# A change to a kernel

A Trainium2 kernel in Tile. Each change is traced through the code before it is run; then its result is given, and at the end why.

## The inputs

From the reference program:

~~~python
D_MODEL = 1024
BATCH = 1
SEQ = 512
DEPTH = 2
DEC_BATCH = 8
DEC_SEQ = 4
PAST_LEN = 512
PAGE_SIZE = 128
N_MIXERS = 2
N_ATTN_LAYERS = (DEPTH + 1) // 2
N_RET_LAYERS = DEPTH // 2
ATT_HEADS = 8
ATT_KV_HEADS = 2
ATT_HEAD_DIM = D_MODEL // ATT_HEADS
ATT_GROUP = ATT_HEADS // ATT_KV_HEADS
IDX_HEADS = 4
IDX_DIM = 64
TOPK_MAX = 256
Q_BLOCK = 128
ATT_SPLITS = (ATT_HEADS * ATT_HEAD_DIM, ATT_KV_HEADS * ATT_HEAD_DIM, ATT_KV_HEADS * ATT_HEAD_DIM,
              IDX_HEADS * IDX_DIM, IDX_DIM, IDX_HEADS)
ATT_IN_DIM = sum(ATT_SPLITS)
NUM_BUCKETS = 32
MAX_DISTANCE = 128
RET_HEADS = D_MODEL // 256
RET_KEY_DIM = D_MODEL // RET_HEADS
RET_VAL_DIM = 2 * RET_KEY_DIM
RET_CHUNK = 128
RET_IN_DIM = 2 * RET_HEADS * RET_KEY_DIM + 2 * RET_HEADS * RET_VAL_DIM
D_FF = 4 * D_MODEL
EPS = 1e-6
kernel_name = "dsa_retention_hybrid_step"
F32 = jnp.float32
_drawn_inputs = setup_inputs
def setup_inputs(seed: int = 0) -> dict:
    key = jax.random.key(seed)
    ks = jax.random.split(key, 20)
    n_pages = PAST_LEN // PAGE_SIZE
    n_used = DEC_BATCH * n_pages
    n_phys = n_used + n_used // 4
    nrm = lambda kk, shape, s: jax.random.normal(kk, shape, F32) * s
    page_table = jax.random.permutation(ks[0], n_phys)[:n_used].reshape(DEC_BATCH, n_pages).astype(jnp.int32)
    return {
        "x_prompt": nrm(ks[1], (BATCH, SEQ, D_MODEL), 1.0),
        "x_sample": nrm(ks[2], (DEC_BATCH, DEC_SEQ, D_MODEL), 1.0),
        "cache_k": nrm(ks[3], (N_ATTN_LAYERS, n_phys, PAGE_SIZE, ATT_KV_HEADS, ATT_HEAD_DIM), 1.0),
        "cache_v": nrm(ks[4], (N_ATTN_LAYERS, n_phys, PAGE_SIZE, ATT_KV_HEADS, ATT_HEAD_DIM), 1.0),
        "cache_kidx": nrm(ks[5], (N_ATTN_LAYERS, n_phys, PAGE_SIZE, IDX_DIM), 1.0),
        "state_ret": nrm(ks[6], (N_RET_LAYERS, DEC_BATCH, RET_HEADS, RET_KEY_DIM, RET_VAL_DIM), 0.1),
        "page_table": page_table,
        "rel_bias": nrm(ks[7], (NUM_BUCKETS, ATT_HEADS), 0.3),
        "ln_mix": 1.0 + nrm(ks[8], (DEPTH, D_MODEL), 0.01),
        "ln_mlp": 1.0 + nrm(ks[9], (DEPTH, D_MODEL), 0.01),
        "att_w_in": nrm(ks[10], (N_ATTN_LAYERS, D_MODEL, ATT_IN_DIM), D_MODEL ** -0.5),
        "att_q_gain": 1.0 + nrm(ks[11], (N_ATTN_LAYERS, ATT_HEAD_DIM), 0.01),
        "att_k_gain": 1.0 + nrm(ks[12], (N_ATTN_LAYERS, ATT_HEAD_DIM), 0.01),
        "att_w_out": nrm(ks[13], (N_ATTN_LAYERS, ATT_HEADS * ATT_HEAD_DIM, D_MODEL), (ATT_HEADS * ATT_HEAD_DIM) ** -0.5),
        "ret_w_in": nrm(ks[14], (N_RET_LAYERS, D_MODEL, RET_IN_DIM), D_MODEL ** -0.5),
        "ret_w_out": nrm(ks[15], (N_RET_LAYERS, RET_HEADS * RET_VAL_DIM, D_MODEL), (RET_HEADS * RET_VAL_DIM) ** -0.5),
        "mlp_w_in": nrm(ks[16], (DEPTH, D_MODEL, D_FF), D_MODEL ** -0.5),
        "mlp_w_out": nrm(ks[17], (DEPTH, D_FF, D_MODEL), D_FF ** -0.5),
    }
def setup_inputs(seed=0):
    import zlib
    import numpy as np
    out = dict(_drawn_inputs(seed))
    spreads = {}
    factors = {'ln_mlp': 4.383, 'att_q_gain': 8.0, 'att_k_gain': 6.089}
    for name, (base, spread) in spreads.items():
        noise = np.random.default_rng([zlib.crc32(name.encode()), seed]).standard_normal(out[name].shape)
        drawn = base * np.exp(spread * noise) if base else spread * noise
        out[name] = __import__('jax').numpy.asarray(drawn.astype(out[name].dtype))
    for name, factor in factors.items():
        out[name] = (out[name] * factor).astype(out[name].dtype)
    return out
~~~

## The kernel

This version passes the check below. Parts that the changes do not touch are left out, as marked.

~~~python
import math
from contextlib import ExitStack, contextmanager
import numpy as np
import concourse.bass as bass
import concourse.tile as tile
from concourse import mybir
from concourse._compat import with_exitstack
from concourse.masks import make_identity
import concourse._compat as _compat
def _warn_once_fixed(msg, *args, **kwargs):
    kwargs.pop("level", None)
_compat.warn_once_per_call_stack = _warn_once_fixed
# ... lines 13 to 18 left out
FT = mybir.dt.float32
# ... lines 20 to 23 left out
OP = mybir.AluOpType
# ... lines 25 to 29 left out
NS = NB * TS
T = SP + NS
# ... lines 32 to 120 left out
def decoder_step(ctx, tc, x_prompt, x_sample, cache_k, cache_v, cache_kidx, state_ret, page_table,
# ... lines 122 to 126 left out
    V, A, G, PE, SY = nc.vector, nc.scalar, nc.gpsimd, nc.tensor, nc.sync
    base = ctx.enter_context(tc.tile_pool(name="base", bufs=1))
    wp = ctx.enter_context(tc.tile_pool(name="wp", bufs=2))
    tmp = ctx.enter_context(tc.tile_pool(name="tmp", bufs=2))
    dram = ctx.enter_context(tc.tile_pool(name="dram", bufs=1, space=bass.MemoryType.DRAM))
    PS = {}
    psum = ctx.enter_context(tc.tile_pool(name="psum", bufs=2, space=bass.MemoryType.PSUM))
    def ps_mm():
        return psum.tile([128, 2, 512], FT, name="mm", tag="mm")
    def ps_a():
        return psum.tile([128, 512], FT, name="pa", tag="pa")
    def ps_b():
        return psum.tile([128, 512], FT, name="pb", tag="pb")
# ... lines 140 to 152 left out
    def open_operands(first, hs):
        if first:
            xc = ctx.enter_context(tc.tile_pool(name="xc", bufs=28, side="right"))
            PS["xs"] = (xc, "xs", 28)
        st = ExitStack()
        PS["fast"] = st.enter_context(tc.tile_pool(name="fast", bufs=1, side="right"))
        PS["hs"] = hs
        return st
    def halves(ps, rows=slice(0, 128)):
        return ps[rows, :, :HALF] if len(ps.shape) == 3 else two(ps[rows])
    def two(ap):
        return ap.rearrange("p (c n) -> p c n", c=2)
# ... lines 165 to 175 left out
    follow, side, held = [], [], []
# ... lines 177 to 184 left out
    def finish(evac, i, ps):
        g = evac(i, ps)
        if g is not None:
            next(g)
            follow.append(g)
# ... lines 190 to 198 left out
    def tick():
        more()
        release()
        for s in side:
# ... lines 203 to 207 left out
    def drain(first, other=(), share=1.0):
        spent = since = 0.0
        while first:
            gens = other if other and spent > 0 else first
            try:
                t = next(gens[0])
                spent += t if gens is first else -t / share
# ... lines 215 to 221 left out
    xsp = inputs.enter_context(tc.tile_pool(name="xsp", bufs=16, side="right"))
# ... lines 223 to 231 left out
    for c in range(4):
        xin.append([hs_tile(FT)[:, :512].rearrange("p (b d) -> p b d", b=2) for _ in range(2)])
# ... lines 234 to 236 left out
        if c % 2 == 0:
            xin_s.append(hs_tile(FT)[:NS, :512])
            SY.dma_start(xin_s[-1], x_sample[:, :, 256 * c:256 * (c + 2)].rearrange("b t d -> (b t) d"))
    ident = base.tile([128, 128], FT, name="ident")
    make_identity(nc, ident)
    ones = base.tile([128, 128], FT, name="ones")
    G.memset(ones, 1.0)
    warm = base.tile([1, 1], FT, name="warm")
    A.activation(warm, ones[:1, :1], AF.Square)
    xT = [base.tile([128, T], FT, name=f"x{k}") for k in range(KT)]
    XS = [None] * KT
    acc = base.tile([128, TP], FT, name="acc")
    G.memset(acc, 0.0)
    gains = base.tile([128, 34], FT, name="gains")
    RB = base.tile([128, T], FT, name="RB")
    v1 = base.tile([128, 8], FT, name="v1")
    cr = base.tile([128, NCR], FT, name="cr")
    ca = ap.tile([128, NCA - NCR], FT, name="ca")
    ptab = base.tile([1, NB * NPG], I32, name="ptab")
    def cst(name, rows=128):
        lo, hi = _CA[name]
        return cr[:rows, lo:hi] if hi <= NCR else ca[:rows, lo - NCR:hi - NCR]
    def rsqrt(x, w):
        y, a = w
        V.tensor_scalar(y.bitcast(I32), x.bitcast(I32), 1, None, op0=OP.logical_shift_right)
        V.tensor_scalar(y.bitcast(I32), y.bitcast(I32), -1.0, 1597463007.0, op0=OP.mult, op1=OP.add)
        for _ in range(3):
            V.tensor_tensor(a, y, y, op=OP.mult)
# ... lines 265 to 272 stand in the diff
        for i, src in enumerate(srcs):
            for j in range(4):
                PE.matmul(ps[32 * j:32 * (j + 1), :QT], ones[:, :32], src[:, QT * j:QT * (j + 1)],
                          start=(i == 0), stop=(i == len(srcs) - 1), skip_group_check=True, tile_position=(0, 32 * j))
        w = tmp.tile([128, T], FT, name="rw", tag="sq").rearrange("p (i n) -> p i n", i=4)
        V.tensor_scalar(w[:, 0], ps[:, :QT], 1.0 / n, EPS, op0=OP.mult, op1=OP.add)
        return rsqrt(w[:, 0], (w[:, 1], w[:, 2]))
    def spread_rows(r, dst):
        pp = ps_a(), ps_b()
        for j in range(4):
            PE.matmul(pp[j // 2][:, QT * (j % 2):QT * (j % 2 + 1)], ident[:, 32 * j:32 * j + 1].to_broadcast([128, 128]), r,
                      start=True, stop=True)
        A.activation(dst[:, :HALF], pp[0][:, :HALF], AF.Copy)
        V.tensor_copy(dst[:, HALF:], pp[1][:, :HALF])
    def token_sums(src):
        ps = ps_b()
        for b in range(5):
            PE.matmul(ps[:, b:b + 1], src[:, 128 * b:128 * (b + 1)], ones[:, 0:1], start=True, stop=True)
        return ps
    def spread(r):
        pa, pb = ps_a(), ps_b()
        for b in range(4):
            PE.matmul(pa[:, 128 * b:128 * (b + 1)], r[:, b:b + 1].to_broadcast([128, 128]), ident, start=True, stop=True)
# ... lines 296 to 311 stand in the diff
        else:
            spread_rows(r, RB)
        norm["pending"] = False
# ... lines 315 to 321 stand in the diff
        xh, xl = XS[k] = (xs_tile(), xs_tile())
        g = gains[:, gi * 8 + k:gi * 8 + k + 1]
        A.activation(xh, xT[k], AF.Identity, scale=g)
        V.scalar_tensor_tensor(xl, xT[k], g, xh.bitcast(FT), op0=OP.mult, op1=OP.subtract)
        square_x(k, KT if gi == 0 else KT - 2)
    late = []
    def square_x(k, n=KT - 2):
        sq = tmp.tile([128, T], FT, name="sq")
        A.activation(sq, xT[k], AF.Square)
        if k >= n:
            late.append(sq)
        elif k == 0:
            G.tensor_copy(acc[:, :T], sq)
        else:
            G.tensor_tensor(acc[:, :T], sq, acc[:, :T], op=OP.add)
    XC = [{} for _ in range(KT // 2)]
    XP = [None] * KT
    def take_pair(k, gi):
        g = gains[:, gi * 8 + k:gi * 8 + k + 1]
        lo, hi = slice(0, HALF), slice(HALF, T)
        def split(h, l, x):
            A.activation(h, x, AF.Identity, scale=g)
            V.scalar_tensor_tensor(l, x, g, h.bitcast(FT), op0=OP.mult, op1=OP.subtract)
        if k % 2 == 0:
            a, b = xs_tile(), hs_tile()
# ... lines 347 to 355 left out
    def combine(i, gi):
        lo, hi = slice(0, HALF), slice(HALF, T)
        x0, x1 = hs_tile(FT), hs_tile(FT)
        for k, x in ((2 * i, x0), (2 * i + 1, x1)):
            A.activation(x, xT[k], AF.Identity, scale=gains[:, gi * 8 + k:gi * 8 + k + 1])
# ... lines 361 to 367 left out
        for src, names in ((t, ("t3", "t4")), (n, ("n1", "n2"))):
            h, l = xs_tile(), xs_tile()
            split_into(h, l, src)
            XC[i].update({names[0]: (h[:, lo], l[:, lo]), names[1]: (h[:, hi], l[:, hi])})
            yield 0.8
    def split_w(view, eng):
# ... lines 374 to 378 left out
        A.activation(h, view, AF.Copy)
        eng.tensor_tensor(l, view, h.bitcast(FT), op=OP.subtract)
        return h, l
    def block(src, k0, nk, c0, cols, xs, evac, m=128, eng=None):
        raw = {}
        def view():
            if "v" not in raw:
                t = raw_tile()
                raw["v"] = t[:, :nk * cols].rearrange("p (k c) -> p k c", k=nk)
                SY.dma_start(raw["v"], src[128 * k0:128 * (k0 + nk), c0:c0 + cols]
# ... lines 389 to 391 left out
        def unit(u):
            got = {}
            def split():
                got["w"] = split_w(view()[:, :, m * per * u:m * per * (u + 1)], eng or V)
                yield nk * per * m / 128 * 0.75
            def parts():
                xx = xs() if callable(xs) else xs
                for t in range(per):
                    yield from tile_of(got["w"], xx, t, m, evac, per * u + t)
            return dict(load=view, split=split, parts=parts, rest=lambda: [])
        return [unit(u) for u in range(cols // (m * per))]
    def tile_of(hl, xs, t, m, evac, i):
        ps = ps_mm()
        n = len(xs)
        for k in range(n):
            xh, xl = xs[k]
            for w, xx in ((hl[0], (xh, xl)), (hl[1], (xh,))):
                for x in xx:
                    for c in range(2):
                        PE.matmul(ps[:m, c, :HALF], w[:, k, m * t:m * (t + 1)],
                                  x[c] if isinstance(x, tuple) else x[:, HALF * c:HALF * (c + 1)],
                                  start=(k == 0 and w is hl[0] and x is xh),
                                  stop=(k == n - 1 and w is hl[1]))
            if k % 2:
                if k == n - 1:
                    if norm["pending"]:
                        z = PS["main"].tile([128, T], FT, name="early", tag=PS["early"][0], bufs=PS["early"][1])
                        A.activation(two(z), halves(ps), AF.Copy)
                        ps = z
                    held.append((evac, i, ps))
                    release()
                yield 1.5
    def fast_block(src, c0, evac):
        got, W = {}, {}
        def view():
            if "v" not in got:
                got["v"] = raw_tile().rearrange("p (k c) -> p k c", k=8)
                SY.dma_start(got["v"], src[:, c0:c0 + 256].rearrange("(k p) c -> p k c", p=128))
            return got["v"]
        def split():
            fp = PS["fast"]
            v = view().rearrange("p (i j) (f c) -> p i j f c", j=2, f=2)
            a11, a21, a12, a22 = (v[:, :, j, f, :] for j in range(2) for f in range(2))
            def part(name, a):
                W[name] = [fp.tile([128, 4, 128], FR, name=n, tag=n, bufs=b) for n, b in (("sh", 6), ("sl", 5))]
                split_into(*W[name], a)
            def add(a, b):
                t = fp.tile([128, 4, 128], FT, name="ss", tag="ss", bufs=3)
                V.tensor_tensor(t, a, b, op=OP.add)
                return t
            part("a11", a11)
            yield 1.5
            part("s3", add(a11, a21))
            yield 1.5
            s1 = add(a21, a22)
# ... lines 447 to 457 left out
        def product(ps, w, x, first=False):
# ... lines 459 to 464 left out
        lo, hi = slice(0, HALF), slice(HALF, T)
        def parts():
            ps = got["ps"] = ps_mm()
# ... lines 468 to 470 left out
            A.activation(r0[:, lo], P, AF.Copy)
            yield 1.5
            product(N, "s3", "t3", True)
            A.activation(r1[:, hi], N, AF.Copy, scale=-1.0)
            yield 1.5
            product(P, "s2", "n2")
            A.activation(r1[:, lo], P, AF.Copy, scale=-1.0)
            yield 1.5
            Q = ps_a()[:, :HALF]
# ... lines 480 to 497 left out
    def run(units):
        ahead, after = [], []
        lead = 0.0
        todo = iter(range(len(units)))
        def prepare():
            nonlocal lead
            while lead < 9.0:
                if not ahead:
                    i = next(todo, None)
                    if i is None:
                        return
                    for u in units[i:i + 3]:
                        u["load"]()
                    ahead.append(units[i]["split"]())
                try:
                    lead += next(ahead[0])
                except StopIteration:
                    ahead.pop(0)
        for u in units:
            u.get("before", int)()
            prepare()
            for n, t in enumerate(u["parts"]()):
                lead -= t
                tick()
                if n % 2 and after:
                    after.pop(0)()
                    lead -= 1.5
                    tick()
                prepare()
            after += u["rest"]()
        for f in after:
            f()
            tick()
    def dense8(src, c0, cols, evac, m=128, eng=None):
        return block(src, 0, 8, c0, cols, XS, evac, m, eng)
    def dense4(src, k0, xs, evac, eng=None):
        return block(src, k0, 4, 0, 512, xs, evac, eng=eng) + \
            block(src, k0, 4, 512, 512, xs, lambda m, ps: evac(m + 4, ps), eng=eng)
    def add_to_x(done=None):
        def evac(m, ps):
            V.tensor_tensor(two(xT[m]), halves(ps), two(xT[m]), op=OP.add)
            if done:
                return done(m)
        return evac
    def split_into(dst_h, dst_l, src):
        A.activation(dst_h, src, AF.Copy)
        V.tensor_tensor(dst_l, src, dst_h.bitcast(FT), op=OP.subtract)
    if True:
        w_in = att_w_in[0]
        pg = ps_a()
        PE.transpose(pg[:, :34], grow, ident[:34, :34])
        V.tensor_copy(gains, pg[:, :34])
        for k in range(KT):
            ps = ps_mm()
            for b in range(4):
                src = xin[k // 2][b // 2][:, b % 2, 128 * (k % 2):128 * (k % 2 + 1)]
                PE.transpose(ps[:, 0, 128 * b:128 * (b + 1)], src, ident)
            PE.transpose(ps[:, 1, :NS], xin_s[k // 4][:, 128 * (k % 4):128 * (k % 4 + 1)], ident[:NS, :NS])
            V.tensor_copy(xT[k][:, :SP], ps[:, 0, :])
            V.tensor_copy(xT[k][:, SP:], ps[:, 1, :NS])
            take_x(k, 0)
# ... lines 559 to 565 stand in the diff
            rb = ap.tile([32, HEADS], FT, name="rb")
            SY.dma_start(rb, rel_bias)
            for c, (lo, hi) in enumerate(((0, 512), (512, NBK))):
                n = hi - lo
                oh = ap.tile([128, 1280], FT, name="oh", tag="P", bufs=3)[:32, :1024].rearrange("p (a n) -> p a n", a=2)
                SY.dma_start(oh[:, :, :n], c_bkt[:, :, lo:hi])
                yield 0.1
                pbk = ps_a()
                PE.matmul(pbk[:8, :n], rb, oh[:, 0, :n], start=True, stop=True)
                brow = ap.tile([8, 512], FT, name="brow", tag="KT", bufs=5)
                V.tensor_tensor(brow[:, :n], pbk[:8, :n], oh[:8, 1, :n], op=OP.add)
                SY.dma_start(brow_s[:, lo:hi], brow[:, :n])
                yield 0.5
        def repeat_bias():
            SY.dma_start(brow_d, brow_s[:, None, :].to_broadcast([HEADS, 128, NBK]))
            yield 0.1
        qiT = [hs_tile(FT) for _ in range(2)]
        kw = hs_tile(FT)[:68]
        kiT = hs_tile(FT)
        kitok = ap.tile([128, 5, 68], FT, name="kitok")
        SC, ready = {}, set()
        nmask = ap.tile([128, 1152], BF, name="nmask")
        qis = ap.tile([128, 2, 4, 32], FT, name="qis")
        G.memset(qis, 0.0)
# ... lines 590 to 595 stand in the diff
                PE.matmul(pq[:, :NS], cst("seldup")[r], qiT[i][r, SP:], start=True, stop=True)
                hi = 2 * i + s
                V.tensor_copy(qis[:, :, :, 4 * hi:4 * hi + 4],
                              pq[:, :NS].rearrange("p (g j t) -> p g j t", g=2, j=4))
        def ev_kw(i, ps):
            V.tensor_tensor(two(kw), halves(ps, slice(0, 68)), two(RB[:68]), op=OP.mult)
            yield
            for c, (lo, hi) in enumerate(((0, 512), (512, T))):
                ps = ps_a()
                PE.matmul(ps[:, :hi - lo], cst("seldup", 64), kw[:64, lo:hi], start=True, stop=True)
                A.activation(kiT[:, lo:hi], ps[:, :hi - lo], AF.Copy)
            ps = ps_b()
            for b in range(5):
                n = 128 if b < 4 else NS
                PE.transpose(ps[:n, 68 * b:68 * (b + 1)], kw[:, 128 * b:128 * b + n], ident[:68, :68])
            A.activation(kitok[:, :4, :], ps[:, :272].rearrange("p (b d) -> p b d", b=4), AF.Copy)
# ... lines 612 to 620 stand in the diff
            for hi in range(4):
                r0 = 64 * (hi % 2)
                ps = ps_a()
                PE.matmul(ps[:, :W], qiT[hi // 2][r0:r0 + 64, 128 * blk:128 * (blk + 1)],
                          kiT[r0:r0 + 64, :W], start=True, stop=True)
                rl = ap.tile([128, 1280], FT, name="rl", tag="P", bufs=3)[:, :W]
                A.activation(rl, ps[:, :W], AF.Relu)
                wi = kitok[:, blk, 64 + hi:65 + hi]
                if hi == 0:
                    V.tensor_scalar(sc, rl, wi, None, op0=OP.mult)
                else:
                    V.scalar_tensor_tensor(sc, rl, wi, sc, op0=OP.mult, op1=OP.add)
                yield W / 600
            V.tensor_tensor(sc[:, W - 128:], sc[:, W - 128:], cst("upto"), op=OP.min)
            ready.add(blk)
        def select(blk):
            m8 = ap.tile([128, 8], FT, name=f"m8{blk}")
            W = 128 * (blk + 1)
            while blk not in ready:
                yield 0.5
            sc = SC[blk]
            for _ in range(TOPK // 8):
                with background():
                    V.max(out=m8, in_=sc)
                    V.match_replace(out=sc, in_to_replace=m8, in_values=sc, imm_value=TAKEN)
                yield W / 480
            o = BLK_OFF[blk] - 128
# ... lines 648 to 655 left out
        def load_kidx():
            kid["t"] = raw_tile().rearrange("p (b n d) -> p b n d", b=NB, n=NPG)
            for j in range(NB * NPG):
                r = SY.value_load(ptab[0:1, j:j + 1], min_val=0, max_val=cache_k.shape[1] - 1)
                pages.append(r)
# ... lines 661 to 664 left out
        def sample_scores():
            while len(ready) < 3:
                yield 0.5
            for gr in range(2):
                ps = ps_b()
                PE.matmul(ps[:, :4], ei[:, gr, :], kitok[:NS, 4, 64:68], start=True, stop=True)
                wj = tmp.tile([128, 4], FT, name="wj")
                wc = tmp.tile([128, 1], FT, name="wc")
# ... lines 673 to 677 left out
            for gr in range(2):
                kis = []
                for j in range(4):
# ... lines 681 to 685 left out
                    if j % 2 == 0:
                        kis.append(hs_tile(FT)[:, :512].rearrange("p (i n) -> p i n", i=2))
                    A.activation(kis[-1][:, j % 2, :], ps[:, :256], AF.Copy)
                    yield 0.2
                pi = ps_mm()
                for n in range(NPG):
                    r = slice(64 * (n % 2), 64 * (n % 2) + 64)
# ... lines 693 to 702 left out
                rls.append(rl)
                yield 1.0
            pscore = ps_mm()
# ... lines 706 to 720 left out
            for _ in range(TOPK_S // 8):
                with background():
                    V.max(out=s8, in_=ss[:, :T])
                    V.match_replace(out=ss[:, :T], in_to_replace=s8, in_values=ss[:, :T], imm_value=TAKEN)
                yield 1.3
            V.max(out=s8, in_=ss[:, :T])
            V.memset(s8[:, TOPK_S % 8:], DUMMY)
            V.match_replace(out=ss, in_to_replace=s8, in_values=ss, imm_value=TAKEN)
            V.tensor_scalar(nsel, ss[:, :T], PRESENT, None, op0=OP.is_gt)
            yield 1.6
        kT = [ap.tile([128, T], FT, name=f"kT{g}") for g in range(KVH)]
        ve = ap.tile([128, 5], FT, name="ve")
        vtok = ap.tile([128, 5, 256], FT, name="vtok")
        def head_norm(ps, gain, out):
            z = hs_tile(FT)
            A.activation(two(z), halves(ps), AF.Copy)
            A.activation(acc[:, :T], z, AF.Square)
            yield
            s = token_sums(acc)
            vv = tmp.tile([128, 8], FT, name="vv")
            V.scalar_tensor_tensor(vv[:, :5], s[:, :5], 1.0 / 128, ve[:, :5], op0=OP.mult, op1=OP.add)
            r = rsqrt_columns(vv[:, :5], 5)
            for _ in range(16):
                yield
# ... lines 745 to 757 stand in the diff
            yield from head_norm(ps, gains[:, 33:34], kT[g])
            yield
            ktok = ap.tile([128, 5, 128], FT, name="ktok", tag="ktok")
            to_tokens(kT[g], ktok)
            SY.dma_start(k_prompt[0, 0, :, g, :].rearrange("(b p) d -> p b d", p=128), ktok[:, :4, :])
# ... lines 763 to 771 stand in the diff
        gq = ap.tile([128, 1], FT, name="gq")
        V.tensor_scalar(gq, gains[:, 32:33], 128.0 ** -0.5, None, op0=OP.mult)
        Qs = []
        for g in range(KVH):
            t = ap.tile([128, 2, 4, HEADS, TS], FT, name=f"Qs{g}")
            G.memset(t, 0.0)
            Qs.append(t)
        qT = {}
        qv = ap.tile([128, 4, 5], FT, name="qv")
        G.memset(qv, 1.0)
        qw = ap.tile([128, 4, 5], FT, name="qw")
        SQ = [None] * 4
        QR = [None] * 2
        def ev_q(h, ps):
            q = qT[h] = hs_tile(FT)
            sq = SQ[h % 4] = hs_tile(FT)
            A.activation(two(sq), halves(ps), AF.Square)
            A.activation(two(q), halves(ps), AF.Identity, scale=gq)
            yield
            if h % 4 == 3:
                g = h // 4
                yield
                pa, pb = ps_a(), ps_b()
                for lo, hi, pp in ((0, SP, pa), (SP, T, pb)):
                    for i in range(4):
# ... lines 797 to 799 left out
                A.activation(rows[:, :SP], pa, AF.Copy)
                V.tensor_copy(rows[:, SP:], pb[:, :NS])
                yield
                pa, pb = ps_a(), ps_b()
                for b in range(4):
                    PE.transpose(pa[:, 128 * b:128 * (b + 1)], rows[:, 128 * b:128 * (b + 1)], ident)
                PE.transpose(pb[:NS, :128], rows[:, SP:], ident)
                V.scalar_tensor_tensor(qv[:, :, :4], pa.rearrange("p (b h d) -> p h b d", b=4, h=4)[:, :, :, 0], 1.0 / 128,
                                       ve[:, None, :4].to_broadcast([128, 4, 4]), op0=OP.mult, op1=OP.add)
                V.scalar_tensor_tensor(qv[:NS, :, 4], pb[:NS, :128].rearrange("p (h d) -> p h d", h=4)[:, :, 0], 1.0 / 128,
                                       ve[:NS, 4:5].to_broadcast([NS, 4]), op0=OP.mult, op1=OP.add)
                r = ap.tile([128, 4, 5], FT, name=f"qr{g}")
                rsqrt(qv.rearrange("p h b -> p (h b)"), [t.rearrange("p h b -> p (h b)") for t in (r, qw)])
# ... lines 813 to 821 left out
                pq = ps_b()
                PE.matmul(pq[:, :128], ones[:NS, :], dq.rearrange("p h n -> p (h n)"), start=True, stop=True)
                for i in range(4):
                    V.tensor_tensor(Qs[g][:, :, :, 4 * g + i, :],
                                    qT[4 * g + i][:, SP:].rearrange("p (g j t) -> p g j t", g=2, j=4),
                                    pq[:, 32 * i:32 * (i + 1)].rearrange("p (g j t) -> p g j t", g=2, j=4), op=OP.mult)
                ready.add(f"queries{g}")
        OS = {}
        def prompt_heads(hs):
            H = {}
            def masks(h):
                s = H[h] = {}
                s["strip"] = ap.tile([128, 512], FT, name="strip", bufs=2)
                SY.dma_start(s["strip"], bass.AP(tensor=brow_d.tensor, offset=brow_d.offset + h * 128 * NBK + 131,
                                                 ap=[[NBK - 1, 128], [1, 512]]))
                P = ap.tile([128, 1280], FT, name="P", tag="P", bufs=3)
                s["P"] = [P[:, BLK_OFF[blk]:BLK_OFF[blk] + 128 * (blk + 1)] for blk in range(4)]
                for blk in (3, 2, 1, 0):
                    ri = QR[h // 4][1][:, h % 4, blk:blk + 1]
                    if blk > 1:
                        A.activation(s["P"][blk], s["strip"][:, 384 - 128 * blk:], AF.Identity, scale=ri)
                    else:
                        G.tensor_scalar(s["P"][blk], s["strip"][:, 384 - 128 * blk:], ri, 1.0, op0=OP.mult, op1=OP.mult)
                    if blk:
                        o = BLK_OFF[blk] - 128
                        G.tensor_tensor(s["P"][blk], s["P"][blk], nmask[:, o:o + 128 * (blk + 1)], op=OP.add)
            def softmax(h):
                s = H[h]
# ... lines 850 to 860 stand in the diff
                    V.scalar_tensor_tensor(mx[:, c], mx[:, c], -1.0, r[:, c], op0=OP.mult, op1=OP.mult)
                    A.activation(P, P, AF.Exp, bias=mx[:, c], scale=r[:, c], accum_out=sm[:, c])
                    V.reciprocal(sm[:, c], sm[:, c])
                    V.tensor_scalar(P, P, sm[:, c], None, op0=OP.mult)
                    yield 0.22 * (blk + 1)
            def values(h):
                s = H[h]
                PT = []
                for j in range(4):
                    n = 128 * (4 - j)
                    ps = ps_b()
                    for blk in range(j, 4):
                        PE.transpose(ps[:, 128 * (blk - j):128 * (blk - j + 1)],
                                     s["P"][blk][:, 128 * j:128 * (j + 1)], ident)
                    t = ap.tile([128, n], FT, name=f"PT{j}", tag="KT", bufs=5)
                    if j % 2:
                        V.tensor_copy(t, ps[:, :n])
                    else:
                        A.activation(t, ps[:, :n], AF.Copy)
                    PT.append(t)
                    yield 0.06 * (4 - j)
                po = ps_a()
                for j in range(4):
                    PE.matmul(po[:, 128 * j:], vtok[:, j, 128 * (h // 4):128 * (h // 4 + 1)], PT[j],
                              start=(j == 0), stop=(j == 3))
# ... lines 886 to 915 left out
        def sample_group(gr):
            K = [gather(cache_k, 4 * gr), gather(cache_k, 4 * gr + 2)]
            Ps = ap.tile([128, T], FT, name="Ps")
            pm = ps_mm()
            for c in range(2):
                PE.matmul(pm[:, c, :HALF], el[:, gr, :], nsel[:, HALF * c:HALF * (c + 1)], start=True, stop=True)
            nb = tmp.tile([128, NS], FT, name="nb")
# ... lines 923 to 925 left out
            V.scalar_tensor_tensor(Ps[:, :HALF], pm[:, 0, :HALF], NEG, bs[:, :HALF], op0=OP.mult, op1=OP.add)
            V.scalar_tensor_tensor(Ps[:, HALF:SP], pm[:, 1, :SP - HALF], NEG, bs[:, HALF:SP], op0=OP.mult, op1=OP.add)
            V.scalar_tensor_tensor(Ps[:, SP:], pm[:, 1, SP - HALF:HALF], NEG, nb, op0=OP.mult, op1=OP.add)
            yield 0.4
            pl = ps_mm()
            for g in range(KVH):
                kts = []
                for j in range(4):
# ... lines 934 to 939 left out
                    else:
                        A.activation(t, ps, AF.Copy)
                    kts.append(t)
# ... lines 943 to 953 left out
            mx = tmp.tile([128, 1], FT, name="mxs")
            sm = tmp.tile([128, 1], FT, name="sms")
            V.tensor_tensor_reduce(out=two(Ps), in0=halves(pl), in1=two(Ps), scale=1.0, scalar=CAUSAL,
                                   op0=OP.add, op1=OP.max, accum_out=mx)
            V.tensor_scalar(mx, mx, -1.0, None, op0=OP.mult)
            A.activation(Ps, Ps, AF.Exp, bias=mx, scale=1.0, accum_out=sm)
# ... lines 960 to 969 left out
            A.activation(PTs[:, :SP], pt, AF.Copy)
# ... lines 971 to 978 left out
                for n in range(NPG) for j in (3, 2, 1, 0)])
            PE.matmul(po[:, :256], PTn, vtok[:NS, 4, :], start=False, stop=True, skip_group_check=True)
            ot = ap.tile([128, 256], FT, name="ot")
            A.activation(ot, po[:, :256], AF.Copy)
            yield 2.5
            pt = ps_b()
            for g in range(KVH):
                PE.transpose(pt[:, 128 * g:128 * (g + 1)], ot[:, 128 * g:128 * (g + 1)], ident)
            for g in range(KVH):
                V.tensor_copy(osT[:, 4 * g:4 * g + 4, 4 * gr:4 * gr + 4, :].rearrange("p h j t -> p j h t"),
                              pt[:, 128 * g:128 * (g + 1)].rearrange("p (j h t) -> p j h t", j=4, h=HEADS)
                              [:, :, 4 * g:4 * g + 4, :])
            yield 0.2
        def sample_into(h):
            s = osT[:, h].rearrange("p b t -> p (b t)")
            split_into(OS[h][0][:, SP:], OS[h][1][:, SP:], s)
        ranks = [scores(3), scores(2), scores(1)]
        early = [make_bias(), load_kidx(), repeat_bias()]
        deferred = [sample_scores()]
        picks = [select(3), select(2), select(1)]
        heads = [prompt_heads(range(4)), prompt_heads(range(4, 8))]
        def queries(g):
            units = []
            for c in range(2):
# ... lines 1003 to 1009 stand in the diff
        for w in (early, deferred, picks):
            drain(w)
        load_bs()
        side.append([[sample_select()], 1.3, 0.0])
        side.append([heads[:1], 0.9, 0.0])
        run(queries(1))
        heads[:1] = side.pop()[0]
        drain(side.pop()[0])
        drain([sample_group(0), sample_group(1)], heads, 1.0)
        for h in range(4):
            sample_into(h)
        side.append([heads, 1.6, 0.0])
        run(dense4(att_w_out[0], 0, lambda: [OS[i] for i in range(4)], add_to_x()))
        settle()
        side.clear()
        drain(heads)
        for h in range(4, 8):
            sample_into(h)
        stage.close()
        inputs.close()
        fast = open_operands(True, PS["hs"])
        run(dense4(att_w_out[0], 4, lambda: [OS[4 + i] for i in range(4)], add_to_x(lambda m: take_pair(m, 2))))
    def mlp(l, done):
        with ExitStack() as st:
# ... lines 1034 to 1036 left out
            def hidden(c, r):
# ... lines 1038 to 1040 left out
                H[c].append((hh, hl))
            def ev_first(i, ps):
                r = mp.tile([128, T], FT, name="r", tag="r", bufs=4)
                V.scalar_tensor_tensor(two(r), halves(ps), 0.0, two(RB), op0=OP.max, op1=OP.mult)
                hidden(0, r)
            def up(c):
                H[c] = []
                def ev(i, r, ps):
                    if i == 0:
                        V.scalar_tensor_tensor(r[:, :HALF], r[:, :HALF], 0.0, RB[:, :HALF], op0=OP.max, op1=OP.mult)
                        V.scalar_tensor_tensor(r[:, HALF:], ps, 0.0, RB[:, HALF:], op0=OP.max, op1=OP.mult)
                    else:
                        V.scalar_tensor_tensor(r, r, 0.0, RB, op0=OP.max, op1=OP.mult)
# ... lines 1054 to 1060 left out
            side.append([gens, 0.7, 0.0])
            def late_load(load):
                skipped = []
                def once():
                    if not skipped:
                        skipped.append(raw_tile())
                    return load()
                return once
            def combined():
                drain(gens)
                side.clear()
# ... lines 1072 to 1079 left out
            run(units)
# ... lines 1081 to 1084 left out
    with ExitStack() as st:
        rp = open_main(st, "ret", ("tz", 3), PS["xs"])
        w_in = ret_w_in[0]
# ... lines 1088 to 1091 left out
        def scale_rot():
            for i in range(2):
                V.tensor_tensor(rot[:, i, :], rot[:, i, :], RB, op=OP.mult)
        start_norm(then=scale_rot)
# ... lines 1096 to 1098 left out
        for i in range(2):
            t = rp.tile([128, 2, 2, 4, 32], FT, name=f"qarr{i}")
            G.memset(t, 0.0)
            qarr.append(t)
            t = rp.tile([128, 4, 32], FR, name=f"atsr{i}")
            A.activation(t.rearrange("p j r -> p (j r)"), ident, AF.Copy, scale=0.0)
            atsr.append(t)
        WJ, AM = (512, 384, 256, 256), (0, 512, 896, 1152)
        am = [rp.tile([128, 1408], FR, name=n) for n in ("amh", "aml")]
        for t in am:
            A.activation(t[:, AM[3]:AM[3] + 128], ident, AF.Copy, scale=0.0)
        ST = {}
        def rotated(c0, name, s, key, after):
            def ev(i, ps):
                cos, sin = two(rot[:, 0, :]), two(rot[:, 1, :])
                if i == 0:
                    out = s[key] = [rp.tile([128, T], FT, name=f"{name}{j}", bufs=1) for j in range(2)]
                    V.tensor_tensor(two(out[0]), halves(ps), cos, op=OP.mult)
                    V.tensor_tensor(two(out[1]), halves(ps), sin, op=OP.mult)
                    yield
                else:
                    out = s[key]
                    b_ = rp.tile([128, T], FT, name="rotb", tag="tz", bufs=3)
                    V.tensor_tensor(two(b_), halves(ps), sin, op=OP.mult)
                    G.tensor_tensor(out[0], out[0], b_, op=OP.subtract)
                    c_ = rp.tile([128, T], FT, name="rotc", tag="tz", bufs=3)
                    V.tensor_tensor(two(c_), halves(ps), cos, op=OP.mult)
                    G.tensor_tensor(out[1], out[1], c_, op=OP.add)
# ... lines 1127 to 1130 left out
            return dense8(w_in, c0, 256, ev)
        def project(h):
            s = ST[h] = {"v": [], "vf": None, "g": []}
            def after_k():
                kr = s["k"]
                kh, kl = s["kd"] = [rp.tile([128, 4, 256], FR, name=n) for n in ("kh", "kl")]
                for jj in range(2):
                    ps = ps_a()
# ... lines 1139 to 1142 left out
                    for j in range(2):
                        jb = 2 * jj + j
                        dec = cst("kdec")[:, 4 * h + jb:4 * h + jb + 1]
                        A.activation(kh[:, jb, :], ps[:, 256 * j:256 * (j + 1)], AF.Identity, scale=dec)
# ... lines 1147 to 1150 left out
                for dt in range(2):
                    G.tensor_copy(krep[:, dt], kr[dt][:, None, SP:].to_broadcast([128, 4, NS]))
# ... lines 1153 to 1159 left out
                A.activation(kst, kf, AF.Copy)
                V.tensor_tensor(kst[64:128, :], kf[64:128, :], kst[64:128, :].bitcast(FT), op=OP.subtract)
            def after_q():
# ... lines 1163 to 1165 left out
                for dt in range(2):
                    for bb in range(2):
                        G.tensor_tensor(qa[:, dt, bb, :, 4 * bb:4 * bb + 4],
# ... lines 1169 to 1172 left out
            def ev_v(e, ps):
# ... lines 1174 to 1178 left out
                V.tensor_tensor(two(z), halves(ps), two(RB), op=OP.mult)
                vr = rp.tile([128, 4, NS], FT, name="vrep")
                G.tensor_copy(vr, z[:, None, SP:].to_broadcast([128, 4, NS]))
                yield
                pa = ps_a()
                for j in range(4):
                    PE.transpose(pa[:, 128 * j:128 * (j + 1)], z[:, 128 * j:128 * (j + 1)], ident)
                split_into(vh[:, :, 128 * e:128 * (e + 1)], vl[:, :, 128 * e:128 * (e + 1)],
                           pa.rearrange("p (j d) -> p j d", j=4))
                pb = ps_b()
                PE.transpose(pb[:, :128], vr.rearrange("p r n -> p (r n)"), ident)
                A.activation(vf[:, 128 * e:128 * (e + 1)], pb[:, :128], AF.Copy)
                if e == 3:
                    vst = s["vst"] = rp.tile([128, 512], FR, name="vst", bufs=1)
                    A.activation(vst, vf, AF.Copy)
# ... lines 1194 to 1198 left out
            for half in range(2):
                v += dense8(w_in, 2048 + 512 * h + 256 * half, 256, lambda i, ps, o=2 * half: ev_v(o + i, ps))
            return kq + v if h else v + kq
        def gate(h):
            def ev_g(i, ps):
                u = rp.tile([128, T], FT, name="gu", tag="tz", bufs=3)
                V.tensor_tensor(two(u), halves(ps), two(RB), op=OP.mult)
                g = hs_tile(FT)
                A.activation(g, u, AF.Sigmoid)
                G.tensor_tensor(g, g, u, op=OP.mult)
                ST[h]["g"].append(g)
            units = []
            for half in range(2):
                units += dense8(w_in, 4096 + 512 * h + 256 * half, 256, ev_g)
            return units
        def core(h):
# ... lines 1215 to 1220 left out
            def load_state(bb):
                S0 = []
                for jp in range(2):
# ... lines 1224 to 1227 left out
                    S0.append(t)
                state[bb] = S0
            for j in range(4):
                n = 128 * (4 - j)
                ps = ps_a()
# ... lines 1233 to 1244 left out
            aw = tmp.tile([128, NS], FT, name="aw", tag="aw", bufs=1)
            ah = tmp.tile([128, NS], FR, name="ah", tag="ah", bufs=1)
            V.tensor_tensor(aw, ps[:, :NS], cst("atts")[:, 32 * h:32 * h + 32], op=OP.mult)
            A.activation(ah, aw, AF.Copy)
# ... lines 1249 to 1253 left out
            po = ps_a()
# ... lines 1255 to 1280 left out
            A.activation(os_, po, AF.Copy)
            yield 1.0
            osT = rp.tile([128, 4, NS], FT, name="osT")
            for e in range(4):
                ps = ps_b()
                for j in range(4):
                    for v, a in ((vh, am[0]), (vh, am[1]), (vl, am[0])):
                        PE.matmul(ps[:, SP - WJ[j]:], v[:, j, 128 * e:128 * (e + 1)], a[:, AM[j]:AM[j] + WJ[j]],
                                  start=(j == 0 and v is vh and a is am[0]), stop=(j == 3 and v is vl))
                    if j == 1:
                        yield 1.1
                if e == 0:
                    pt = ps_a()
# ... lines 1294 to 1302 left out
                sq = acc if e == 0 else tmp.tile([128, T], FT, name="sq")
                A.activation(sq[:, :SP], ps, AF.Square)
                A.activation(sq[:, SP:T], osT[:, e, :], AF.Square)
                if e:
                    G.tensor_tensor(acc[:, :T], sq, acc[:, :T], op=OP.add)
                yield 0.65
            for dt in range(2):
                ps = ps_b()
                for j in range(4):
                    for k, v in ((kh, vh), (kh, vl), (kl, vh)):
                        PE.matmul(ps, k[:, j, 128 * dt:128 * (dt + 1)], v[:, j, :],
                                  start=(j == 0 and k is kh and v is vh), stop=(j == 3 and k is kl))
                    yield 0.65
                so = rp.tile([128, 512], FT, name="so", tag="tz", bufs=3)
                A.activation(so, ps, AF.Copy)
# ... lines 1318 to 1323 left out
            for e in range(4):
# ... lines 1325 to 1328 left out
                s["o"].append((oh_, ol_))
# ... lines 1330 to 1333 left out
        def during(units, gens, rate):
            side.append([gens, rate, 0.0])
            run(units)
            settle()
            drain(gens)
            side.clear()
        run(project(0))
# ... lines 1341 to 1348 left out
    run(final)
    settle()
    def emit(m):
        yield
        pa, pb = ps_a(), ps_b()
        for b in range(4):
            PE.transpose(pa[:, 128 * b:128 * (b + 1)], xT[m][:, 128 * b:128 * (b + 1)], ident)
        PE.transpose(pb[:NS, :128], xT[m][:, SP:], ident)
        y = hs_tile(FT)[:, :SP]
        ys = tmp.tile([NS, 128], FT, name="ys", bufs=1)
        A.activation(y, pa, AF.Copy)
        V.tensor_copy(ys, pb[:NS, :128])
# ... lines 1361 to 1373 left out
def kernel(**inputs):
# ... lines 1375 to 1380 left out
    for name in _INS + _CONSTS:
        a = np.ascontiguousarray(given[name])
        arrays[f"in_{name}_dram"] = a
        args.append(nc.dram_tensor(f"in_{name}_dram", a.shape, mybir.dt.from_np(a.dtype), kind="ExternalInput").ap())
    for i, (shape, dtype) in enumerate(_OUTS):
        dt = mybir.dt.from_np(np.dtype(dtype))
        args.append(nc.dram_tensor(f"out_{i}_dram", shape, dt, kind="ExternalOutput").ap())
# ... lines 1388 to 1391 left out
~~~

## The check

Each version is built for the chip and then run in the instruction-level simulator with its race detector on. The run must end, and the outputs must be finite and agree with the reference within bounds. A version can fail by a data race, a semaphore race, a deadlock, NaN or inf, wrong values, a read of memory that it has not written, or a refusal by the build. The simulator fills memory that was never written with NaN and refuses most reads of bytes that still belong to an earlier tile. Tile gives a tile its slot at its first write; tiles of one tag take their slots in the order in which the code first writes them, while other ready work may be reordered; a deadlock over slots is found when the kernel is built.

## Change 1, to the kernel above

~~~diff
--- before.py
+++ after.py
@@ -265,8 +265,9 @@
             V.scalar_tensor_tensor(a, a, -0.5, x, op0=OP.mult, op1=OP.mult)
             V.scalar_tensor_tensor(y, a, 1.5, y, op0=OP.add, op1=OP.mult)
         return y
-    def rsqrt_columns(x, n):
-        return rsqrt(x, [tmp.tile([128, 20], FT, name=m)[:, :n] for m in ("rsy", "rsa")])
+    def rsqrt_columns(x, n, y=None):
+        w = [tmp.tile([128, 20], FT, name=m)[:, :n] for m in (("rsa",) if y is not None else ("rsy", "rsa"))]
+        return rsqrt(x, w if y is None else [y] + w)
     QT = T // 4
     def row_rsqrt(srcs, n):
         ps = ps_b()
@@ -296,16 +297,16 @@
         PE.matmul(pb[:, :NS], r[:NS, 4:5].to_broadcast([NS, 128]), ident[:NS, :NS], start=True, stop=True)
         return pa, pb[:, :NS]
     def finish_norm(columns, then):
-        if columns:
+        if columns is not None:
             ps = token_sums(acc)
             V.tensor_scalar(v1[:, :5], ps[:, :5], 1.0 / D, EPS, op0=OP.mult, op1=OP.add)
-            r = rsqrt_columns(v1[:, :5], 5)
+            r = rsqrt_columns(v1[:, :5], 5, columns)
         else:
             r = row_rsqrt([acc] + late, D)
             late.clear()
         for _ in range(3):
             yield
-        if columns:
+        if columns is not None:
             a, b = spread(r)
             A.activation(RB[:, :512], a, AF.Copy)
             V.tensor_copy(RB[:, 512:], b)
@@ -315,7 +316,7 @@
         if then:
             yield
             then()
-    def start_norm(columns=False, then=None):
+    def start_norm(columns=None, then=None):
         norm["pending"] = True
         follow.append(finish_norm(columns, then))
     def take_x(k, gi):
@@ -559,7 +560,8 @@
         SY.dma_start(ca, c_all[:, NCR:])
         SY.dma_start(cr, c_all[:, :NCR])
         SY.dma_start(ptab, page_table.rearrange("b n -> (b n)").rearrange("(o n) -> o n", o=1))
-        start_norm(columns=True)
+        rcol = ap.tile([128, 5], FT, name="rcol")
+        start_norm(columns=rcol)
         brow_s = dram.tile([HEADS, NBK], FT, name="brow_s")
         brow_d = dram.tile([HEADS, 128, NBK], FT, name="brow_d")
         def make_bias():
@@ -590,6 +592,10 @@
         def ev_qi(i, ps):
             V.tensor_tensor(two(qiT[i]), halves(ps), two(RB), op=OP.mult)
             yield
+            if i:
+                side.append([ranks, 2.0, 0.0])
+                side.append([deferred, 0.7, 0.0])
+                side.append([picks, 1.0, 0.0])
             for s in range(2):
                 pq = ps_b()
                 r = slice(64 * s, 64 * s + 64)
@@ -612,9 +618,6 @@
             A.activation(kitok[:NS, 4, :], ps[:NS, 272:340], AF.Copy)
             SY.dma_start(kidx_prompt[0, 0].rearrange("(b p) d -> p b d", p=128), kitok[:, :4, :64])
             SY.dma_start(kidx_sample[0].rearrange("b t d -> (b t) d"), kitok[:NS, 4, :64])
-            side.append([ranks, 2.0, 0.0])
-            side.append([deferred, 0.7, 0.0])
-            side.append([picks, 1.0, 0.0])
         def scores(blk):
             W = 128 * (blk + 1)
             sc = SC[blk] = ap.tile([128, 512], FT, name="sc", tag="KT", bufs=5)[:, :W]
@@ -745,13 +748,18 @@
             a, b = spread(r)
             V.scalar_tensor_tensor(out[:, :SP], z[:, :SP], gain, a, op0=OP.mult, op1=OP.mult)
             V.scalar_tensor_tensor(out[:, SP:], z[:, SP:], gain, b, op0=OP.mult, op1=OP.mult)
-        def to_tokens(src, dst):
+        def to_tokens(src, dst, scale=None):
             pa, pb = ps_a(), ps_b()
             for b in range(4):
                 PE.transpose(pa[:, 128 * b:128 * (b + 1)], src[:, 128 * b:128 * (b + 1)], ident)
             PE.transpose(pb[:NS, :128], src[:, SP:], ident)
-            A.activation(dst[:, :4, :], pa.rearrange("p (b d) -> p b d", b=4), AF.Copy)
-            A.activation(dst[:NS, 4, :], pb[:NS, :128], AF.Copy)
+            if scale is None:
+                A.activation(dst[:, :4, :], pa.rearrange("p (b d) -> p b d", b=4), AF.Copy)
+                A.activation(dst[:NS, 4, :], pb[:NS, :128], AF.Copy)
+                return
+            for b in range(4):
+                A.activation(dst[:, b, :], pa[:, 128 * b:128 * (b + 1)], AF.Identity, scale=scale[:, b:b + 1])
+            A.activation(dst[:NS, 4, :], pb[:NS, :128], AF.Identity, scale=scale[:NS, 4:5])
         def ev_k(g, ps):
             if g == 0:
                 V.tensor_scalar(ve, v1[:, :5], EPS, None, op0=OP.mult)
@@ -763,9 +771,9 @@
             SY.dma_start(k_sample[0, :, :, g, :].rearrange("b t d -> (b t) d"), ktok[:NS, 4, :])
         def ev_v(g, ps):
             z = hs_tile(FT)
-            V.tensor_tensor(two(z), halves(ps), two(RB), op=OP.mult)
+            A.activation(two(z), halves(ps), AF.Copy)
             yield
-            to_tokens(z, vtok[:, :, 128 * g:128 * (g + 1)])
+            to_tokens(z, vtok[:, :, 128 * g:128 * (g + 1)], rcol)
             if g:
                 SY.dma_start(v_prompt[0, 0].rearrange("(b p) g d -> p b (g d)", p=128), vtok[:, :4, :])
                 SY.dma_start(v_sample[0].rearrange("b t g d -> (b t) (g d)"), vtok[:NS, 4, :])
@@ -850,11 +858,13 @@
                 mx = tmp.tile([128, 4], FT, name="mx")
                 sm = tmp.tile([128, 4], FT, name="sm")
                 r = QR[h // 4][0][:, h % 4, :]
+                pm, pq = ps_mm(), ps_a()
+                banks = {3: pm[:, 0, :512], 2: pm[:, 1, :384], 1: pq[:, :256], 0: pq[:, 256:384]}
                 for blk in (3, 2, 1, 0):
                     W = 128 * (blk + 1)
                     c = slice(blk, blk + 1)
                     P = s["P"][blk]
-                    ps = ps_a()
+                    ps = banks[blk]
                     PE.matmul(ps[:, :W], qT[h][:, 128 * blk:128 * (blk + 1)], kT[h // 4][:, :W], start=True, stop=True)
                     V.tensor_tensor_reduce(out=P, in0=ps[:, :W], in1=P, scale=1.0, scalar=CAUSAL,
                                            op0=OP.add, op1=OP.max, accum_out=mx[:, c])
@@ -1003,7 +1013,7 @@
                 units += dense8(w_in, 512 * g + 256 * c, 256, lambda i, ps, c=c: ev_q(4 * g + 2 * c + i, ps), eng=V if g else G)
             return units
         side.append([early, 0.7, 0.0])
-        run(dense8(w_in, 1536, 256, ev_qi) + dense8(w_in, 1792, 68, ev_kw, m=68) + dense8(w_in, 1024, 256, ev_k, eng=G)
+        run(dense8(w_in, 1792, 68, ev_kw, m=68) + dense8(w_in, 1536, 256, ev_qi) + dense8(w_in, 1024, 256, ev_k, eng=G)
             + dense8(w_in, 1280, 256, ev_v, eng=G) + queries(0))
         settle()
         side.clear()
~~~

### Trace

1. The diff, hunk by hunk.
   - `rsqrt_columns`: optional output `y`; with it only the `rsa` scratch of `tmp` is taken, and `rsy` is not.
   - `finish_norm`, `start_norm`: `columns` becomes a tile or None.
   - New `rcol`, [128, 5] fp32 from `ap`, passed to the first norm.
   - `ev_qi`, `ev_kw`: the three `side.append` calls move from the kw evacuation to the second qi evacuation.
   - `to_tokens`: optional per-partition `scale`, five ScalarE instructions in place of two.
   - `ev_v`: raw copy from PSUM; the factor is applied after the transpose from `rcol`.
   - `softmax`: four score blocks now lie in one `mm` tile (two banks) and one `pa` tile, where each block took its own `pa`.
   - `run(...)`: the kw unit (m=68) goes ahead of the two qi tiles (m=128).

2. `rsqrt_columns`. With `y = rcol`, w is a one-element list, and `[y] + w` gives `(rcol, rsa[:, :5])` to `y, a = w`. The first instruction, `V.tensor_scalar(y.bitcast(I32), x.bitcast(I32), 1, None, op0=OP.logical_shift_right)`, writes rcol[:, 0:5] from `v1[:, :5]`, so all 20 bytes are written before any read. `head_norm` passes no `y` and keeps the two scratch tiles. Closed.

3. `columns is not None`. Printed callers are `start_norm(columns=rcol)` and `start_norm(then=scale_rot)`. The first takes the column path, the second the row path, as before. Calls in omitted lines cannot be checked; a call without the argument behaves the same. Space grows by about one small padded slot in `ap`; the total cannot be formed.

4. Is `rcol` indexed by the same token as the transposed V? `token_sums` puts the sum for tokens 128b to 128b+127 into column b, partition = token within the block. `to_tokens` transposes `src[:, 128*b:...]`, so output partition p of block b is token 128b+p, and `scale[:, b:b + 1]` matches. Block 4 uses `scale[:NS, 4:5]`, 32 rows. The product commutes with the transpose, since the factor is constant along features. ScalarE computes func(scale*in+bias), and the Trainium skill's ScalarE page allows a [128,1] per-partition scale. `ev_v` comes after kw, qi and k, long after the norm. Closed.

5. The moved side work. `scores` needs `kitok`, `kiT` and both `qiT`. After the reorder, kw's evacuation precedes the two qi tiles, and the append sits after `V.tensor_tensor(two(qiT[i]), ...)` and a yield, for i=1 only. `qis` for i=1 is filled in the same generator step, with no yield printed between. `sample_scores` also waits on `len(ready) < 3`. Closed.

6. The softmax banks. `pm[:, 0, :512]` and `pm[:, 1, :384]` are each within one 2 KiB bank. `pq[:, :256]` and `pq[:, 256:384]` share a bank: widths 256 and 128 match W for blk 1 and 0. `ps[:, :W]` equals each slice exactly. Blk 0's `start=True` clears bits but not data, and blk 1 is a completed one-matmul group, so nothing is lost; Tile serialises same-bank accesses by two engines.
   Slots: `pm` now lives across the yields of blocks 3 and 2 beside `tile_of`'s own `mm` tile, or beside `pl` in `sample_group`. Those are two slots, and there are two. A third user would be `pscore` in `sample_select`, whose lines are partly left out; a slot deadlock there is possible but not shown.

7. The reorder in `run`. Which assumptions did the first tile carry? `tile_of` contains, at k == n-1:
   `if norm["pending"]:`
   `z = PS["main"].tile([128, T], FT, name="early", ...)`
   `A.activation(two(z), halves(ps), AF.Copy)`.
   `halves(ps)` has the default `rows=slice(0, 128)`, hence it reads ps[0:128, 0:2, :272]. The matmuls wrote `ps[:m, c, :HALF]`. For qi, m=128, and read equals written. For kw, m=68, and rows 68 to 127 are not written by this tile.

8. Is the norm pending when the kw tile ends? `start_norm` sets `norm["pending"] = True` and appends an unstarted generator. `finish_norm` stops at three yields (`for _ in range(3): yield`) before `spread` and `norm["pending"] = False`, so the fourth `next` clears the flag.
   In the run the first unit's `parts` yields at k=1, 3, 5 and 7. The `tick()` calls before the k=7 code are those after k=1, 3 and 5: three. `after` is empty, so no extra tick. `tick` begins with `more()`, whose body is left out; with one step per follower per tick, the generator stands at its third yield at k=7 and pending is still True. The fourth tick comes after the k=7 yield, which is after the copy.
   The existence of the `early` copy fits a norm still pending at the first tile. Under the old order that tile was qi with all 128 rows, and kw, third, came after the fourth tick. Under the new order kw is that tile.

9. What lies in rows 68 to 127? The `mm` slot was last used by the input transposes in the `for k in range(KT)` loop: bank 0 columns 0:512 on all rows, bank 1 only `:NS` = 32 columns on all rows. A matmul with M=68 changes data only in the rows it names; the Trainium skill's PSUM page says that the inactive partitions of a written quadrant get the bit while the data is untouched. So the Copy reads rows 68 to 127 of a bank that still holds an earlier tile's transposes, and columns 32 to 271 of bank 1 that those transposes did not write. No other write to the new tile occurs between: only the matmuls of `tile_of` touch `ps`.

10. Does any later line make it harmless? `ev_kw` reads `halves(ps, slice(0, 68))`, and `halves` of the 2-D early tile also cuts rows to 68, so the numbers themselves would be unaffected. The check refuses the read itself, however: bytes that belong to an earlier tile, or that the tile never wrote. The fault is in the ScalarE read and does not need its result to be consumed.

11. Weighing. The column factor, the side queue and the bank packing trace clean, with a weak slot question in step 6. The copy of `early` over 128 rows after a 68-row product comes at the first projection tile, before anything in softmax, and on every schedule, given one `more()` step per tick. The remaining doubt is the unseen body of `more()`. The forecast is that the version fails by reading unwritten or stale PSUM rows 68 to 127 in `tile_of`.

Verdict before the run: it reads memory that it has not written, or goes out of bounds (chance of passing: 6 in 100).

### Result

The version read memory that it had not written, or went out of bounds.

~~~text
RuntimeError: Attempt to read data for psum tensor mm_299 (id: 10) accessed memory that's potentially conflicting with
  - mm_221 (line 135, id: 8)
~~~

## Trying a fix

Steps 7 to 9 found it: the early copy in tile_of reads 128 rows after kw's 68-row product. In the message, mm_299 is the tile read, and mm_221, from line 135 in ps_mm, is the earlier tile still owning the unwritten bytes. Limiting both copy operands to m rows keeps kw first.

~~~diff
--- before.py
+++ after.py
@@ -418,5 +418,5 @@
                     if norm["pending"]:
                         z = PS["main"].tile([128, T], FT, name="early", tag=PS["early"][0], bufs=PS["early"][1])
-                        A.activation(two(z), halves(ps), AF.Copy)
+                        A.activation(two(z[:m]), halves(ps, slice(0, m)), AF.Copy)
                         ps = z
                     held.append((evac, i, ps))
~~~

For kw the copy now reads and writes rows 0 to 67, exactly what the matmuls filled and ev_kw later takes; for m=128 nothing changes, and no space is added. The remaining risk is what may be hidden behind the first fault in the simulator; a slot deadlock over the softmax tiles pm and pq is not part of it, since that is found when the kernel is built, and the failing version was built and ran. The left-out lines keep such a later fault open, but a pass is more likely. Chance of passing: 77 in 100.

The patched version passed the check.

The run confirms that the 128-row copy was the only thing the check refused (the patched version was not run on a chip). The patch cures the fault: the copy no longer reads rows that the tile did not write. It adds no wait and gives up no part of the change. The feared slot deadlock did not arise in this build. The printed lines show no other place to mend.

## Why change 1 failed

The deciding rule comes from the check: it refuses most reads of bytes that still belong to an earlier tile, this ScalarE copy's among them, even where the value is never used.

The same line stands in the passing kernel. There the first tile was a qi tile with m=128, and kw came third, after the flag was cleared.

By the code only the checker objects: `ev_kw` takes `slice(0, 68)`, so the stale rows would be copied into `early` and never used (not run on a chip).

The trace in hindsight. Steps 7 to 9 decided it.

Steps 7 and 9 hold, and so does step 8 as far as the lines are printed; two side remarks in step 6 do not. Recounted: T=544 gives HALF=272, yields fall at k=1, 3, 5 and 7, and the fourth `next` clears the flag.

Step 8 rests on the left-out body of `more()`; the result agrees with one step per tick. Step 5's "kw's evacuation precedes the two qi tiles" leans on the left-out `release`, since by step 8 kw is held past its last product. Step 6 puts `pscore` in `sample_select`, which is likely false: in the printed lines it directly follows the loop that fills `rls`, in what reads as the body of `sample_scores`, and `deferred`, which holds that generator, is drained before `heads` start. Step 6 also has `pm` live across the yields of blocks 3 and 2, which is false: its last read is block 2's `V.tensor_tensor_reduce`, ahead of that block's yield, so it lives across block 3's yield only. The patched version keeps the softmax packing and passed.

To carry over. When blocks of different m are reordered, check each shared path that only some blocks take, here the `early` copy while the norm is pending, and compare the rows it reads by default with the rows `ps[:m]` writes.
